# A change to a kernel

A Trainium2 kernel in raw Bass. Each change is traced through the code before it is run; then its result is given, and at the end why.

## The inputs

From the reference program:

~~~python
D_MODEL = 1024
BATCH = 1
SEQ = 128
DEPTH = 2
DEC_BATCH = 1
DEC_SEQ = 1024
PAST_LEN = 128
GRID_W = 64
CHUNK = 64
Q_BLOCK = 128
CONV_W = 3
EPS = 1e-6
GDN_HEADS = 4
GDN_DK = 128
GDN_DV = 128
GDN_WIDTH = GDN_HEADS * GDN_DV
N_HEADS = 8
KV_HEADS = 2
HEAD_DIM = 64
GROUP = N_HEADS // KV_HEADS
ATTN_WIDTH = N_HEADS * HEAD_DIM
KV_WIDTH = KV_HEADS * HEAD_DIM
ATTN_SCALE = HEAD_DIM ** -0.5
ROT_AXIS = HEAD_DIM // 2
ROPE_BASE = 10000.0
SSM_HEADS = 16
SSM_HEAD_DIM = 64
D_INNER = SSM_HEADS * SSM_HEAD_DIM
SSM_GROUPS = 2
SSM_STATE = 128
SSM_XBC = D_INNER + 2 * SSM_GROUPS * SSM_STATE
IN_SPLITS = (3 * GDN_WIDTH, GDN_WIDTH, 2 * GDN_HEADS, 2 * GDN_HEADS,
             ATTN_WIDTH, KV_WIDTH, KV_WIDTH, ATTN_WIDTH,
             SSM_XBC, D_INNER, 2 * SSM_HEADS,
             3 * D_MODEL)
IN_WIDTH = sum(IN_SPLITS)
kernel_name = 'hybrid_gdn_gqa_ssd_prefix_dit_step'
~~~

The reference program's inputs, by name, type and shape:

~~~text
x_prompt: float32 [1, 128, 1024]
x_sample: float32 [1, 1024, 1024]
cache_k: float32 [1, 2, 128, 2, 64]
cache_v: float32 [1, 2, 128, 2, 64]
state_gdn: float32 [1, 2, 2, 4, 128, 128]
state_ssm: float32 [1, 2, 2, 16, 64, 128]
c: float32 [1, 1024]
c_ctx: float32 [1024]
norm_w: float32 [2, 1024]
w_mod: float32 [2, 1024, 3072]
b_mod: float32 [2, 3072]
w_in: float32 [2, 1024, 9008]
gdn_conv_w: float32 [2, 3, 1536]
gdn_a_log: float32 [2, 2, 4]
gdn_dt_bias: float32 [2, 2, 4]
gdn_norm_w: float32 [2, 128]
attn_q_norm: float32 [2, 64]
attn_k_norm: float32 [2, 64]
ssm_conv_w: float32 [2, 3, 1536]
ssm_conv_b: float32 [2, 1536]
ssm_a_log: float32 [2, 2, 16]
ssm_dt_bias: float32 [2, 2, 16]
ssm_d: float32 [2, 16]
ssm_norm_w: float32 [2, 1024]
w_branch_a: float32 [2, 512, 1024]
w_branch_b: float32 [2, 512, 1024]
w_branch_c: float32 [2, 1024, 1024]
w_out: float32 [2, 1024, 1024]
final_norm_w: float32 [1024]
~~~

## The kernel

This version passes the check below. Parts that the changes do not touch are left out, as marked.

~~~python
from contextlib import ExitStack
import numpy as np
import concourse.bass as bass
from concourse import mybir
ALU = mybir.AluOpType
ACT = mybir.ActivationFunctionType
F32 = mybir.dt.float32
F32R = mybir.dt.float32r
AX_X = mybir.AxisListType.X
P = 128
DEPTH = 2
D_MODEL = 1024
# ... lines 13 to 88 left out
def backbone_kernel(nc, A, O, table, rope_table):
    with ExitStack() as ctx:
# ... lines 91 to 376 left out
        waits_held = sem("waits_held")
# ... lines 378 to 431 left out
        g_clear = sem("g_clear")
        beta_in = sem("beta_in")
# ... lines 434 to 477 left out
        ssm_prod = [sem(f"ssm_prod{i}") for i in range(2)]
# ... lines 479 to 481 left out
        g_mm = [sem(f"g_mm{i}") for i in range(2)]
        g_ev = [sem(f"g_ev{i}") for i in range(2)]
        g_r = [sem(f"g_r{i}") for i in range(2)]
        g_v = [sem(f"g_v{i}") for i in range(2)]
        g_qs = [sem(f"g_qs{i}") for i in range(2)]
        g_qv = [sem(f"g_qv{i}") for i in range(2)]
        g_xz = [sem(f"g_xz{i}") for i in range(2)]
        at_t = [sem(f"at_t{i}") for i in range(2)]
        at_c = [sem(f"at_c{i}") for i in range(2)]
        mod_in = [sem(f"mod_in{i}") for i in range(4)]
        scan_in = [[sem(f"scan_in{d}{i}") for i in range(2)] for d in range(2)]
        def barrier(e, l, k):
            e.sem_inc(waits_held, 1)
            e.drain().then_inc(phase_done, 1)
            e.wait_ge(phase_done, l * 5 * NPH + 5 * k)
            e.sem_inc(waits_held, 1)
        NEXT = DEPTH - 1
        def gate_done(l, r):
            return 5 + l * 14 + r + 1
        def next_done(l, g):
            return 5 + l * 14 + 5 + g + 1
        def rows_done(l, i):
            return 4 + l * 12 + i + 1
        def tiles(e, body):
            with e.Fori(0, NT // 2) as i:
                for p in range(2):
                    body(i * 2 + p, p, i)
            body(NT - 1, 0, NT // 2)
        def scan_tile(t, d):
            return NS if is_tile(t, NS) else t if d == 0 else (NS - 1) - t
        def states_before(l, t):
            return l * 17 + 8 + t + 1
        def turned_heads(p):
            return PSUM[:, 3072 * p:3072 * p + 768]
        def is_tile(t, u):
            return isinstance(t, int) and t == u
        def cols(t):
            return slice(t * P, t * P + P) if isinstance(t, int) else bass.ds(t * P, P)
        def one(c):
            return slice(c, c + 1) if isinstance(c, int) else bass.ds(c, 1)
        def nth(l, t, k, of):
            return (l * of + k) * NT + t
        def loaded(l, p, i, k):
            return ((l * 3 + k) * (5 - p) + i + 1) * 16
        def job_of(what, t):
            return JOBS.index((what, t))
        def squared_at(l, what, t):
            return (l * 4 + 2) * NT + SQUARES.index((what, t)) + 1
        def y_step(l, what, t):
            return l * 3 * NT + NT + Y_STEPS.index((what, t)) + 1
        def rows_of(kt, p):
            return (half_hi[p], half_lo[p][1]) if kt == 4 else (full_hi[p], full_lo[p][1])
        def scan_loaded(l, p, count):
            return (l * (33 - 2 * p) + count) * 16
        def blocks_in(e, c, d):
            at = slice(c * SOLVE, (c + 1) * SOLVE)
            for h in range(GH):
                e.dma_start(u_raw[c * 32 + h:c * 32 + 32:GH, d].rearrange("t (j i) -> t j i", i=SOLVE),
                            gdn_tile_d[0:NS, at, 6 * d, h * P + c * SOLVE:h * P + c * SOLVE + SOLVE]).then_inc(beta_in, 16)
            e.dma_start(u_raw[32 * d + c:32 * d + 16:4, 2].rearrange("h (j i) -> h j i", i=SOLVE),
                        gdn_tile_d[NS, at, 6 * d].rearrange("j (h t) -> h j t", t=P)[:, :, at]).then_inc(beta_in, 16)
        def tile_loads(e, t):
            for d in range(2):
                tt = tile_of(t, d)
                in_ = scan_in[d][t % 2] if t else beta_in
                e.dma_start(av_t[d][t % 2][:], gdn_tile_d[tt, :, 3 * d:3 * d + 4:3]).then_inc(in_, 16)
                e.dma_start(qk_t[d][t % 2][:], proj_d[tt, :, B_GDN:B_GDN + 8]).then_inc(in_, 16)
        def kq_loads(e, t):
            for d in range(2):
                e.dma_start(kq_t[d][t % 2][:], gdn_tile_d[tile_of(t, d), :, 3 * d + 1:3 * d + 3]).then_inc(kq_in[t % 2], 16)
        def inverse_loads(e, t):
            for d in range(2):
                tt = tile_of(t, d)
                in_ = scan_in[d][t % 2] if t else beta_in
                for c in range(4):
                    at = slice(c * SOLVE, (c + 1) * SOLVE)
                    src = xy_d[d, c * 32 + tt * 4:c * 32 + tt * 4 + 4] if tt < NS else xy_p_d[d, 4 * c:4 * c + 4]
                    e.dma_start(gd[d]["XY"][t % 2][at, :, at], src.rearrange("h x (j i) -> j h x i", i=SOLVE)).then_inc(in_, 16)
        def slot(l, t, h):
            return l * (NS * AH + 1) + t * AH + h
        def stored_count(l, t):
            return (l * (5 - t % 2) + t // 2) * 16
        def tile_of(t, d):
            return t if d == 0 or t == NS else NS - 1 - t
        def made(l, t, what):
            inverse = ("T5", "X5", "Y5", "T6", "Y6")
            if what in inverse:
                if t == 0:
                    return l * 87 + 1 + inverse.index(what)
                t -= 1
            if t < NS - 1:
                return l * 87 + 5 + t * 10 + 1 + ("KS", "QS", "YR", "T5", "KV", "X5", "Y5", "T6", "QV", "Y6").index(what)
            if t == NS - 1:
                return l * 87 + 75 + 1 + ("KS", "QS", "YR", "T5", "X5", "Y5", "T6", "QV", "Y6").index(what)
            return l * 87 + 84 + 1 + ("YR", "KV", "QV").index(what)
        def turned(l, t, what):
            return l * 5 * NT + t * 5 + 1 + ("T5", "X5", "Y5", "T6", "Y6").index(what)
        def slot_of(d, p, k):
            return (av_t, kq_t)[k[0]][d][p][:, 1 - k[1] if d else k[1]]
        LOWER5 = ((slice(32, 64), slice(0, 32)), (slice(96, 128), slice(64, 96)))
        UPPER5 = tuple((c, r) for r, c in LOWER5)
        T5_AT = (LOWER5, UPPER5)
        Y5_AT = (UPPER5, LOWER5)
        X5_AT = (LOWER5[0], UPPER5[1])
        FIRST, SECOND = slice(0, 64), slice(64, 128)
        T6_AT = ((SECOND, FIRST), (FIRST, SECOND))
        Y6_AT = ((FIRST, SECOND), (SECOND, FIRST))
        def split_count(l, m):
            return l * (NG // 2) + m
        def load_group(sp, l, p, m, src):
            sp.wait_ge(w_ready[p], split_count(l, m) + 1)
            sp.dma_start(w_raw[p][:, 0:src.shape[1], 0:src.shape[2]], src).then_inc(w_loaded[p], 16)
        def split_in_place(dve, l, g):
            n, p = G_ATT + g, g % 2
            hi, (raw, lo) = (half_hi[p], half_lo[p]) if g < 8 else (full_hi[p], full_lo[p])
            dve.wait_ge(w_loaded[p], 16 * split_count(l, n // 2) + 16)
            dve.tensor_copy(hi[:], raw[:])
            dve.drain()
            dve.tensor_tensor(lo[:], raw[:], hi[:].bitcast(F32), ALU.subtract).then_inc(w_ready[p], 1)
        def split_group(dve, l, n, p, m, kt):
            dve.wait_ge(w_loaded[p], 16 * split_count(l, m) + 16)
            dve.wait_ge(acc_ready[1], l * NG + n + 1)
            dve.tensor_copy(w_hi[p][:, 0:kt], w_raw[p][:, 0:kt])
            dve.drain()
            dve.tensor_tensor(w_lo[p][:, 0:kt], w_raw[p][:, 0:kt], w_hi[p][:, 0:kt].bitcast(F32),
                              ALU.subtract).then_inc(w_ready[p], 1)
        def multiply_group(pe, l, n, p, m, kt, x_hi, x_lo):
# ... lines 609 to 623 left out
        def groups(e, base, count, body):
            with e.Fori(0, count // 2) as i:
# ... lines 626 to 628 left out
        def _(sp):
# ... lines 630 to 644 left out
            with sp.Fori(0, DEPTH) as l:
# ... lines 646 to 685 left out
                barrier(sp, l, 1)
# ... lines 687 to 690 left out
                sp.wait_ge(g_clear, l * 3 + 1)
                for c in range(4):
                    at = slice(c * SOLVE, (c + 1) * SOLVE)
                    sp.dma_start(beta_p[at, 0:2], betarow_d[:, 0:NS * GH, at].rearrange("d r j -> r d j")).then_inc(beta_in, 16)
                for d in range(2):
                    sp.dma_start(beta_p[32 * d:32 * d + 16, 2], betarow_d[d, NS * GH:].rearrange("h (c j) -> (h c) j", c=4)).then_inc(beta_in, 16)
# ... lines 697 to 702 left out
                barrier(sp, l, 2)
# ... lines 704 to 721 left out
                sp.dma_start(v_all[:, NT], A["cache_v"][0, l].rearrange("t g d -> t (g d)")).then_inc(x_in_sb, 16)
                sp.wait_ge(qk_done, l * NT + 9)
                sp.dma_start(O["cache_k"][0, l].rearrange("t g d -> t (g d)"), qk[0][:, AH:10].rearrange("p h d -> p (h d)")).then_inc(states_out, 16)
                sp.dma_start(O["cache_v"][0, l].rearrange("t g d -> t (g d)"), v_all[:, NS]).then_inc(states_out, 16)
                sp.wait_ge(states_out, l * 96 + 32)
                barrier(sp, l, 3)
                def zb_load(t):
                    sp.dma_start(z_b[:], proj_d[t, :, B_ZB:B_ZB + 4]).then_inc(zb_in, 16)
                def ob_store(t, p):
                    sp.wait_ge(gated, nth(l, t, 0, 3) + 1)
                    sp.dma_start(obz_d[:, :, cols(t)].rearrange("k p t -> p k t"), o_bz[p][:]).then_inc(ob_out[p], 16)
                zb_load(0)
                for t in range(NT):
                    ob_store(t, t % 2)
                    if t < NS:
                        zb_load(t + 1)
                barrier(sp, l, 4)
                def xin_load(t, p):
                    sp.dma_start(xin[p][:], proj_d[t, :, B_XBC:B_XBC + 12]).then_inc(tile_in[p], 16)
                def tokens_out(t):
                    sp.wait_ge(sp_xr, l * NT + t + 1)
                    for d in range(2):
                        if d:
                            sp.wait_ge(pool_made, l * 3 * NT + t + 1)
                        sp.dma_start(ssm_tok_d[d][t][:, 0:D_MODEL], x_rest[t % 2][d][:].rearrange("p h q -> p (h q)")).then_inc(tile_stored, 16)
                        sp.dma_start(ssm_tok_d[d][t][:, D_MODEL:1280], xt[t % 2][:, D_MODEL:1280]).then_inc(tile_stored, 16)
                xin_load(0, 0)
                xin_load(1, 1)
                sp.wait_ge(xy_done, l * 4 + 4)
                for d in range(2):
                    sp.dma_start(xy_d[d], xy_out[:, d]).then_inc(xy_stored, 16)
                    for h in range(GH):
                        sp.dma_start(xy_p_d[d, h::4], xy_out[32 * d + 4 * h:32 * d + 4 * h + 4, 2]).then_inc(xy_stored, 16)
                for d in range(2):
                    sp.dma_start(s_io[d][:], A["state_ssm"][0, l, d].rearrange("(b h) p n -> (h p) b n", h=2)).then_inc(state_in[d], 16)
                for t in range(NT):
                    tokens_out(t)
                    if t + 2 < NT:
                        xin_load(t + 2, t % 2)
                sp.wait_ge(tile_stored, (l + 1) * NT * 64)
                barrier(sp, l, 5)
                def ssm_loads(t, d):
                    tt = scan_tile(t, d)
                    if t != NS - 1:
                        sp.dma_start(xs[d][t % 2][:], ssm_tok_d[d][tt]).then_inc(scan_in[d][t % 2], 16)
                    if t != NS:
                        sp.dma_start(c_t[d][t % 2][:], proj_d[tt, :, B_XBC + 10:B_XBC + 12]).then_inc(scan_in[d][t % 2], 16)
                for t in range(NT):
                    for d in range(2):
                        if t >= 2:
# ... lines 772 to 787 stand in the diff
                    j, p, raw = g % 4, g % 2, (half_lo if g < 8 else full_lo)[g % 2][0]
                    src = A[name][l].rearrange("(k p) n -> p k n", p=P)[:, :, j * GW:(j + 1) * GW]
                    if g >= 2:
                        sp.wait_ge(acc_ready[1], acc_done(l, G_ATT + g - 2, 1))
                        sp.sem_inc(waits_held, 1)
                    sp.wait_ge(w_ready[p], split_count(l, (G_ATT + g) // 2) + 1)
                    sp.dma_start(raw[:], src).then_inc(w_loaded[p], 16)
                def wide_load(u):
                    blk, b, gate = u % 8, u % 2, branches[u // 8][2]
                    if u == 24:
                        sp.wait_ge(acc_ready[1], acc_done(l, G_SSM + 3, 1))
                        sp.sem_inc(waits_held, 1)
                    sp.wait_ge(wide_free[b], l * 16 + u // 2 + 1)
                    dst = wide_br[b] if u < 24 else wide[b]
                    if u < 24:
                        sp.dma_start(dst[:].rearrange("p (t n) -> p t n", n=P), proj_d[:, :, gate + blk].rearrange("t p n -> p t n")).then_inc(wide_in[b], 16)
                    else:
                        sp.dma_start(dst[:], x_d[blk]).then_inc(wide_in[b], 16)
                def zc_load(t):
                    sp.dma_start(z_c[t % 2][:], proj_d[t, :, B_ZC:B_ZC + KT]).then_inc(tile_in[t % 2], 16)
                def za_load(t):
                    sp.dma_start(z_a[t % 2][:], proj_d[t, :, B_ZA:B_ZA + 4]).then_inc(ain_in[t % 2], 16)
                def job_load(job):
                    what, t = job
                    if t + 2 < NT:
                        sp.wait_ge(gated, (l * 3 + 1) * NT + job_of(what, t) + 1)
                        (za_load if what == "o" else zc_load)(t + 2)
                for t in range(2, NT):
                    for d in range(2):
                        sp.wait_ge(g_mm[d], made(l, t - 2, "YR"))
                        sp.sem_inc(waits_held, 1)
                    inverse_loads(sp, t)
                    tile_loads(sp, t)
                    for d in range(2):
                        sp.wait_ge(g_mm[d], made(l, t - 2, "QV"))
                    kq_loads(sp, t)
                    if t == 2:
                        for p in range(2):
                            sp.wait_ge(ob_out[p], (l + 1) * (5 - p) * 16)
                            sp.sem_inc(waits_held, 1)
                        sp.dma_start(ob_raw[:], obz_d.rearrange("k p t -> p k t")).then_inc(zb_in, 16)
                for d in range(2):
                    sp.wait_ge(g_mm[d], made(l, NS - 1, "QV"))
                    sp.sem_inc(waits_held, 1)
                weights_load(0)
                weights_load(1)
                for t in range(2):
                    zc_load(t)
                    za_load(t)
                for d in range(2):
                    sp.wait_ge(state[d], (l + 1) * 17)
                    sp.dma_start(O["state_gdn"][0, l, d].rearrange("h k v -> k h v"), gd[d]["S"][:]).then_inc(states_out, 16)
                barrier(sp, l, 7)
# ... lines 841 to 859 left out
        def _(pe):
# ... lines 861 to 907 left out
            with pe.Fori(0, DEPTH) as l:
# ... lines 909 to 930 left out
                def gate_products(run):
# ... lines 932 to 936 left out
                    elif run == 4:
# ... lines 938 to 940 left out
                def decay_products(run):
# ... lines 942 to 946 left out
                    elif run == D_SUMS:
# ... lines 948 to 952 left out
                    elif run == D_ROWS:
# ... lines 954 to 962 left out
                    elif run == D_LAST:
# ... lines 964 to 978 left out
                barrier(pe, l, 1)
# ... lines 980 to 1001 left out
                barrier(pe, l, 2)
# ... lines 1003 to 1042 left out
                barrier(pe, l, 3)
# ... lines 1044 to 1084 left out
                for t in range(NS):
                    for h in range(AH):
# ... lines 1087 to 1090 left out
                        elif t + 1 < NS:
# ... lines 1092 to 1101 left out
                        elif h:
                            values(t, h - 1)
                        elif t:
# ... lines 1105 to 1121 left out
                barrier(pe, l, 4)
# ... lines 1123 to 1166 left out
                barrier(pe, l, 5)
                for d in range(2):
                    pe.wait_ge(state_in[d], l * 32 + 16)
                    for b in range(8):
                        last = pe.transpose(PSUM[:, d * 2048 + b * P:d * 2048 + (b + 1) * P], s_io[d][:, b], ident)
                    last.then_inc(ssm_prod[d], 1)
                def ssm_step(t, p, loads):
                    for d in range(2):
                        pe.wait_ge(scan_in[d][p], scan_loaded(l, p, loads))
                        pe.wait_ge(state[d], l * 17 + (t + 1))
                        for g in range(SG):
                            last = pe.matmul(bank(4 * d + g), c_t[d][p][:, g], s_ssm[d][:, g * 512:(g + 1) * 512], start=True, stop=True)
                        last.then_inc(ssm_prod[d], 1)
                        if is_tile(t, NS - 1):
                            continue
                        for g in range(SG):
                            last = pe.matmul(bank(4 * d + 2 + g), xs[d][p][:, 1024 + g * P:1024 + (g + 1) * P],
                                             xs[d][p][:, g * 512:(g + 1) * 512], start=True, stop=True)
                        last.then_inc(ssm_prod[d], 1)
                with pe.Fori(0, 3) as i:
                    for p in range(2):
                        ssm_step(i * 2 + p, p, i * 2 + 2)
                ssm_step(NS - 2, 0, 8)
                ssm_step(NS - 1, 1, 7)
                for d in range(2):
                    pe.wait_ge(scan_in[d][0], scan_loaded(l, 0, 9))
                    pe.sem_inc(waits_held, 1)
                    for b in range(8):
                        last = pe.matmul(bank(4 * d + 2, P, b * P), xs[d][0][:, b * P:(b + 1) * P],
                                         xs[d][0][:, 1024 + b // 4 * P:1024 + (b // 4 + 1) * P], start=True, stop=True)
                    last.then_inc(ssm_prod[d], 1)
                barrier(pe, l, 6)
                def products(d, n, lhs, rhs):
                    for h in range(GH):
                        last = pe.matmul(bank(n, P, h * P), lhs(h), rhs(h), start=True, stop=True)
                    last.then_inc(g_mm[d], 1)
                def operand(t, d, k):
                    return lambda h: slot_of(d, t % 2, k)[:, h * P:(h + 1) * P]
                def x_of(t, d):
                    return gd[d]["XY"][t % 2][:, 0::2]
                def y_of(t, d):
                    return gd[d]["XY"][t % 2][:, 1::2]
                def blocks(n, h, at, lhs, rhs):
                    for rs, cs in at:
                        width = cs.stop - cs.start
                        last = pe.matmul(bank(n, width, h * P + cs.start)[rs], lhs[:, rs], rhs[:, cs], start=True, stop=True)
                    return last
                def both(body):
                    for h in range(GH):
                        for d in range(2):
                            last = body(d, h)
                            if h == GH - 1:
                                last.then_inc(g_mm[d], 1)
                def t_five(t):
                    for d in range(2):
                        if t:
                            pe.wait_ge(scan_in[d][t % 2], scan_loaded(l, t % 2, 9 - 2 * (t % 2) + 6 * (t // 2 + t % 2)))
                            pe.sem_inc(waits_held, 1)
                        else:
                            pe.wait_ge(beta_in, l * 928 + 928)
                            pe.sem_inc(waits_held, 1)
                        if t >= 2:
                            pe.wait_ge(g_xz[d], l * 7 + t - 1)
                            pe.wait_ge(g_qv[d], l * NT + t - 1)
                            pe.sem_inc(waits_held, 1)
                    both(lambda d, h: blocks(4 * d, h, T5_AT[d], operand(t, d, K_A)(h), x_of(t, d)[:, h]))
                def xy_five(t):
                    for d in range(2):
                        pe.wait_ge(g_ev[d], turned(l, t, "T5"))
                        pe.sem_inc(waits_held, 1)
                    both(lambda d, h: blocks(4 * d + 1, h, (X5_AT[d],), y_of(t, d)[:, h], gd[d]["T"][:, h]))
                    if t:
                        for d in range(2):
                            pe.wait_ge(g_qs[d], l * NT + t)
                            pe.sem_inc(waits_held, 1)
                    both(lambda d, h: blocks(4 * d + 2, h, Y5_AT[d], gd[d]["T"][:, h], y_of(t, d)[:, h]))
                def t_six(t):
                    for d in range(2):
                        if 0 < t < NS:
                            pe.wait_ge(state[d], states_before(l, t))
                        pe.wait_ge(g_ev[d], turned(l, t, "X5"))
                        pe.sem_inc(waits_held, 1)
                    both(lambda d, h: blocks(4 * d + 3, h, (T6_AT[d],), operand(t, d, K_A)(h), x_of(t, d)[:, h]))
                def y_six(t):
                    for d in range(2):
                        pe.wait_ge(g_ev[d], turned(l, t, "T6"))
                        pe.sem_inc(waits_held, 1)
                    both(lambda d, h: blocks(4 * d + 1, h, (Y6_AT[d],), gd[d]["T6"][:, h], y_of(t, d)[:, h]))
                t_five(0)
                xy_five(0)
                t_six(0)
                y_six(0)
                for t in range(NT):
                    n, p, more = l * NT + t, t % 2, t + 1 < NT
                    if more:
                        for d in range(2):
                            pe.wait_ge(state[d], states_before(l, t))
                            products(d, 4 * d + 3, lambda h: qk_t[d][p][:, 4 + h], lambda h: gd[d]["S"][:, h])
                        for d in range(2):
                            pe.wait_ge(g_ev[d], turned(l, t, "Y6"))
                            products(d, 4 * d + 2, lambda h: qk_t[d][p][:, h], lambda h: gd[d]["S"][:, h])
                    for d in range(2):
                        y = y_of(t, d)
                        if more:
                            pe.wait_ge(g_r[d], n + 1)
                            products(d, 4 * d + 1, lambda h: y[:, h], lambda h: gd[d]["R"][:, h])
                        else:
                            pe.wait_ge(g_ev[d], turned(l, t, "Y6"))
                            products(d, 4 * d + 1, lambda h: y[:, h], operand(t, d, K_V))
                    if more:
                        t_five(t + 1)
                    pe.wait_ge(kq_in[p], (l * (5 - p) + t // 2 + 1) * 32)
# ... lines 1279 to 1296 left out
                barrier(pe, l, 7)
# ... lines 1298 to 1406 left out
        def _(act):
# ... lines 1408 to 1422 left out
            with act.Fori(0, DEPTH) as l:
# ... lines 1424 to 1438 left out
                def decay_copies(run):
# ... lines 1440 to 1443 left out
                    elif run == D_ROWS:
# ... lines 1445 to 1452 left out
                    elif run == D_LAST:
# ... lines 1454 to 1456 left out
                for run, (kind, pairs, col, _) in enumerate(PROJ_RUNS):
                    def body(n, p, m, j, kind=kind, st=stored, cv=conv, tq=th):
                        for b in range(2):
# ... lines 1460 to 1467 left out
                            elif kind == "kv_small" and j == 1:
# ... lines 1469 to 1492 left out
                barrier(act, l, 1)
# ... lines 1494 to 1519 left out
                barrier(act, l, 2)
# ... lines 1521 to 1557 left out
                    if t >= 2:
                        stack_out(t - 2)
                    if t == NT:
                        high_parts(NT)
                stack_out(NT)
                barrier(act, l, 3)
                for t in range(NS):
                    for h in range(AH):
                        m, s = slot(l, t, h), h % 2
                        act.wait_ge(at_m, m + 1)
                        act.activation(prob[s][:], PSUM[:, 1536 * s:1536 * s + T], ACT.Exp, bias=row_max[:, t % 2, h:h + 1],
                                       accum_out=row_sum[:, t % 2, h:h + 1]).then_inc(at_e, 1)
                        act.wait_ge(at_t[1], m + 1)
                        act.activation(prob_t[s][:, 4:9], PSUM[:, 1536 * s + 512:1536 * s + T].rearrange("p (j t) -> p j t", t=P), ACT.Copy).then_inc(at_c[1], 1)
                m = slot(l, NS, 0)
                act.wait_ge(at_m, m + 1)
                act.activation(prob[0][:, 0:1024], prob[0][:, 0:1024], ACT.Exp).then_inc(at_e, 1)
                act.wait_ge(at_t[1], m + 1)
                act.activation(prob_t[0][:, 4:8], PSUM[:, 2048:2560].rearrange("p (j t) -> p j t", t=P), ACT.Copy).then_inc(at_c[1], 1)
                barrier(act, l, 4)
                for t in range(NT):
                    n, p = l * NT + t, t % 2
                    act.wait_ge(transposed, nth(l, t, 2, 5) + 1)
                    if t >= 2:
                        act.wait_ge(tile_stored, (n - 1) * 64)
                    act.activation(xt[p][:], PSUM[:, 0:1280], ACT.Copy).then_inc(out_ready, 1)
                    for d in range(2):
                        for half in range(2):
                            act.wait_ge(sp_d, n * 4 + 2 * d + half + 1)
                            if t:
                                act.wait_ge(sp_w, n * 4 - 3 + 2 * half + d)
                            hs = slice(8 * half, 8 * half + 8)
                            src = PSUM[:, 1536 + 1024 * half:2560 + 1024 * half].rearrange("p (h l) -> p h l", l=P)
                            act.activation(e_ssm[d][:, hs], src, ACT.Exp).then_inc(sp_e, 1)
                    if t >= 2:
                        act.wait_ge(sp_yd, (n - 1) * 2)
                    for h in range(SH):
                        last = act.activation(d_x[p][:, h], xt[p][:, h * SP_:(h + 1) * SP_], ACT.Copy, scale=rows[:, 80 + h:81 + h])
                    last.then_inc(sp_dx, 1)
                barrier(act, l, 5)
                for d in range(2):
                    act.wait_ge(ssm_prod[d], l * 17 + 1)
                    act.activation(s_ssm[d][:], PSUM[:, d * 2048:d * 2048 + 1024], ACT.Copy).then_inc(state[d], 1)
                for d in range(2):
                    act.dma_start(gd[d]["S"][:], A["state_gdn"][0, l, d].rearrange("h k v -> k h v")).then_inc(state_in[d], 16)
                tile_loads(act, 0)
                kq_loads(act, 0)
                act.wait_ge(g_clear, l * 3 + 3)
                act.sem_inc(waits_held, 1)
                act.wait_ge(xy_stored, l * 160 + 160)
                act.sem_inc(waits_held, 1)
                inverse_loads(act, 0)
                for d in range(2):
                    act.wait_ge(ssm_prod[d], l * 17 + 17)
                    act.activation(s_io[d][:], PSUM[:, d * 2048 + 1024:d * 2048 + 2048].rearrange("p (b n) -> p b n", n=P), ACT.Copy).then_inc(ssm_s_out, 1)
                barrier(act, l, 6)
                def take(t, d, what, n, at, buf, first, step, scale):
                    act.wait_ge(g_mm[d], made(l, t, what))
                    for rs, cs in at:
                        src = bank(n).rearrange("p (h t) -> p h t", t=P)[rs, :, cs]
                        last = act.activation(buf[rs, first::step, cs], src, ACT.Copy, scale=scale)
                    last.then_inc(g_ev[d], 1)
                def take_t5(t, d):
                    take(t, d, "T5", 4 * d, T5_AT[d], gd[d]["T"], 0, 1, -1.0)
                def take_x5(t, d):
                    take(t, d, "X5", 4 * d + 1, (X5_AT[d],), gd[d]["XY"][t % 2], 0, 2, 1.0)
                def take_y5(t, d):
                    take(t, d, "Y5", 4 * d + 2, Y5_AT[d], gd[d]["XY"][t % 2], 1, 2, 1.0)
                def take_t6(t, d):
                    take(t, d, "T6", 4 * d + 3, (T6_AT[d],), gd[d]["T6"], 0, 1, -1.0)
                def take_y6(t, d):
                    take(t, d, "Y6", 4 * d + 1, (Y6_AT[d],), gd[d]["XY"][t % 2], 1, 2, 1.0)
                def take_all(t, ds):
                    for f in (take_x5, take_y5, take_t6, take_y6):
                        for d in ds:
                            f(t, d)
                for d in range(2):
                    take_t5(0, d)
                take_all(0, range(2))
                for t in range(NT):
                    for d in range(2):
                        act.wait_ge(g_mm[d], made(l, t, "YR"))
                        act.activation(gd[d]["V"][:].rearrange("p h t -> p (h t)"), bank(4 * d + 1), ACT.Copy).then_inc(g_v[d], 1)
                    if t + 1 < NT:
                        for d in range(2):
                            take_t5(t + 1, d)
                        take_all(t + 1, range(2))
                barrier(act, l, 7)
                def square_o(t):
                    if t:
                        act.wait_ge(sums_made, nth(l, t - 1, 2, 4) + 1)
                    act.activation(o_sq[:], o_acc[:, t].rearrange("p (h d) -> p h d", d=GD), ACT.Square).then_inc(squared, 1)
                def square_y(t):
                    act.wait_ge(gated, (l * 3 + 1) * NT + job_of("y", t) + 1)
                    act.wait_ge(y_summed, l * NT + t)
                    act.activation(y_sq[:], y_t[:, t], ACT.Square).then_inc(squared, 1)
                def o_high(t):
                    act.wait_ge(gated, (l * 3 + 1) * NT + job_of("o", t) + 1)
                    act.activation(b_hi[:, 0:4, cols(t)], o_t[:, t], ACT.Copy).then_inc(hi_made, 1)
                def y_high_b(t):
                    act.wait_ge(pool_made, y_step(l, "w", t))
                    act.activation(y_hi_b[:, :, cols(t)], y_t[:, t, 4:KT], ACT.Copy).then_inc(hi_made, 1)
                def y_high_a(t):
                    act.activation(b_hi[:, 4:KT, cols(t)], y_t[:, t, 0:4], ACT.Copy).then_inc(hi_made, 1)
                square_o(0)
                for s, (what, t) in BESIDE[0].items():
# ... lines 1664 to 1669 left out
                    elif t + 1 < NT:
# ... lines 1671 to 1699 left out
        def _(pool):
# ... lines 1701 to 1732 left out
            with pool.Fori(0, DEPTH) as l:
# ... lines 1734 to 1750 left out
                for kind, pairs, col, blk in PROJ_RUNS:
# ... lines 1752 to 1764 left out
                    elif stored + 2 * pairs == 35:
# ... lines 1766 to 1780 left out
                barrier(pool, l, 1)
                pool.memset(beta_p[:], 0.0)
                pool.memset(u_raw[:, 2], 0.0)
                pool.drain().then_inc(g_clear, 1)
                pool.sem_inc(g_clear, 1)
# ... lines 1786 to 1800 left out
                barrier(pool, l, 2)
# ... lines 1802 to 1820 left out
                barrier(pool, l, 3)
# ... lines 1822 to 1836 left out
                barrier(pool, l, 4)
# ... lines 1838 to 1851 left out
                barrier(pool, l, 5)
# ... lines 1853 to 1858 left out
                pool.drain().then_inc(g_clear, 1)
# ... lines 1860 to 1865 left out
                barrier(pool, l, 6)
# ... lines 1867 to 1880 left out
                barrier(pool, l, 7)
# ... lines 1882 to 1891 left out
                for what, t in BESIDE[0].values():
                    if what == "y":
                        weigh_y(t)
                    elif t + 1 < NT:
# ... lines 1896 to 1903 left out
        def _(dve):
# ... lines 1905 to 1924 left out
            with dve.Fori(0, DEPTH) as l:
# ... lines 1926 to 1934 left out
                def modulation(first, count, src):
                    dve.tensor_tensor(mod[:, first:first + count], src,
                                      over(vec[:, V_BMOD + first:V_BMOD + first + count], 2), ALU.add)
# ... lines 1938 to 1968 left out
                def decay_values(run):
# ... lines 1970 to 1979 left out
                    elif run == D_TERMS:
# ... lines 1981 to 2008 left out
                    elif run == D_SUMS:
# ... lines 2010 to 2024 left out
                    elif run == D_LAST:
# ... lines 2026 to 2030 left out
                for run, (kind, pairs, col, _) in enumerate(PROJ_RUNS):
                    def body(n, p, m, j, kind=kind, st=stored, cv=conv, tq=th):
                        for b in range(2):
# ... lines 2034 to 2046 left out
                            elif kind == "silu":
# ... lines 2048 to 2057 left out
                    elif run == len(PROJ_RUNS) - 1:
# ... lines 2059 to 2073 left out
                barrier(dve, l, 1)
# ... lines 2075 to 2097 left out
                barrier(dve, l, 2)
# ... lines 2099 to 2107 left out
                    dve.wait_ge(a_v, l * NT + t + 1)
                    dve.tensor_tensor(qk[p][:], turned_heads(p)[:, 0:640].rearrange("p (h d) -> p h d", d=AD), over(q_r[p][:], AD), ALU.mult)
                    dve.drain()
                    dve.tensor_tensor(qk[p][:], qk[p][:], qk_gain[:], ALU.mult).then_inc(scaled, 1)
                    dve.drain()
                    dve.tensor_tensor(qk_c[p][:], qk[p][:], again(rope[:, t, 0], 10), ALU.mult)
                def rotate(t):
                    p = t % 2
                    dve.wait_ge(a_sin, l * NT + t + 1)
                    dve.tensor_tensor(qk[p][:], qk_c[p][:], qk_s[p][:], ALU.add).then_inc(qk_done, 1)
                def low_parts(t):
                    p = t % 2
                    dve.wait_ge(a_hi, l * (NT + 1) + t + 1)
                    if t < NT:
                        dve.tensor_tensor(q_hl[p][:, :, AD:P], qk[p][:, 0:AH], q_hl[p][:, :, 0:AD].bitcast(F32), ALU.subtract)
                        src = qk[p][:, AH:10]
                    else:
                        src = ain[1][:, 0].rearrange("p (g d) -> p g d", d=AD)
                    four = "p g (c d) -> p g c d"
                    dve.tensor_tensor(k_ll[p][:].rearrange(four, c=2), src.unsqueeze(2).broadcast_to([P, KVH, 2, AD]),
                                      k_hh[p][:].bitcast(F32).rearrange(four, c=2), ALU.subtract).then_inc(a_split, 1)
                head_sums(0)
                for t in range(NT + 1):
                    dve.drain()
                    if t:
                        rotate(t - 1)
                    if t + 1 < NT:
                        head_sums(t + 1)
                    if t < NT:
                        scale_heads(t)
                    if t:
                        low_parts(t - 1)
                low_parts(NT)
                dve.wait_ge(mod_used, next_done(l, 8))
                dve.tensor_copy(mod[:, 0:16], bank(5, 32, GW).rearrange("p (k c) -> p k c", c=2))
                barrier(dve, l, 3)
                def head_max(t, h):
                    dve.wait_ge(at_s, slot(l, t, h) + 1)
                    dve.tensor_reduce(row_max[:, t % 2, h:h + 1], PSUM[:, 1536 * (h % 2):1536 * (h % 2) + T], AX_X, ALU.max, negate=True).then_inc(at_m, 1)
                def prompt_max():
                    m = slot(l, NS, 0)
                    dve.wait_ge(at_s, m + 1)
                    dve.tensor_reduce(row_max[:, 0], heads(PSUM[:, 0:1024]), AX_X, ALU.max, negate=True)
                    dve.drain()
                    dve.wait_ge(at_t[1], m - 1)
                    dve.tensor_tensor(heads(prob[0][:, 0:1024]), heads(PSUM[:, 0:1024]), over(row_max[:, 0], P), ALU.add).then_inc(at_m, 1)
                def square(x):
                    return x.rearrange("p (j i) -> p j i", i=SOLVE)
                u4 = u_sol[:].rearrange("p s (j i) -> p s j i", i=SOLVE)
                w4 = w_inv[:].rearrange("p s (j i) -> p s j i", i=SOLVE)
                blocks = ((0, slice(0, P), 0), (1, slice(0, P), 1), (2, slice(0, 32), 0), (2, slice(32, 64), 1))
                def solve_begin():
                    dve.wait_ge(beta_in, l * 928 + 736)
                    dve.tensor_scalar(bk2_p[:], u_raw[:, :, 0:SOLVE * SOLVE:SOLVE + 1], EPS, None, ALU.add)
                    dve.drain()
                    dve.reciprocal(bk2_p[:], bk2_p[:])
                    dve.drain()
                    dve.tensor_tensor(bk2_p[:], bk2_p[:], beta_p[:], ALU.mult)
                    dve.drain()
                def solve_product(m):
                    shape = [P, 3, m, SOLVE - m]
                    part = u_tmp[:, :, 0:m * (SOLVE - m)].rearrange("p s (j i) -> p s j i", i=SOLVE - m)
                    dve.drain()
                    dve.tensor_tensor(part, u4[:, :, 0:m, m:m + 1].broadcast_to(shape), w4[:, :, m:m + 1, m:SOLVE].broadcast_to(shape), ALU.mult)
                def solve_update(m):
                    part = u_tmp[:, :, 0:m * (SOLVE - m)].rearrange("p s (j i) -> p s j i", i=SOLVE - m)
                    dve.drain()
                    dve.tensor_tensor(w4[:, :, 0:m, m:SOLVE], w4[:, :, 0:m, m:SOLVE], part, ALU.subtract)
                def solve_slot(i):
                    if i < 4:
                        if i == 0:
                            solve_begin()
                        s, rs, d = blocks[i]
                        dst = u_sol[rs, s].rearrange("p (i j) -> p j i" if d else "p (j i) -> p j i", i=SOLVE)
                        dve.tensor_tensor(dst, square(u_raw[rs, s]), over(bk2_p[rs, s], SOLVE), ALU.mult)
                    elif i < 8 or 54 <= i < 58:
                        m = 35 - i if i < 8 else 58 - i
                        solve_product(m)
                        solve_update(m)
                    elif i < 54:
                        m = 27 - (i - 8) // 2
                        if i % 2:
                            solve_update(m)
                        else:
                            solve_product(m)
                    elif i < 62:
                        if i == 58:
                            dve.drain()
                        s, rs, d = blocks[i - 58]
                        scale = over(bk2_p[rs, s], SOLVE) if d else again(bk2_p[rs, s], SOLVE)
                        dve.tensor_tensor(square(xy_out[rs, s, 1 - d]), square(w_inv[rs, s]), scale, ALU.mult).then_inc(u_done, 1)
                def out_scale(t):
                    dve.reciprocal(inv_sum[:], row_sum[:, t % 2])
                    dve.drain()
                    dve.tensor_scalar(inv_sum[:], inv_sum[:], 0.5, None, ALU.mult)
                    dve.drain()
                    dve.wait_ge(at_v, l * NT + t + 1)
                    dve.tensor_tensor(o_att[:], bank(7).rearrange("p (h d) -> p h d", d=AD), over(inv_sum[:], AD), ALU.mult).then_inc(o_norm, 1)
                def out_gate(t):
                    dve.wait_ge(zb_in, l * 160 + t * 16 + 16)
                    dve.wait_ge(o_tr, l * NT + t + 1)
                    if t >= 2:
                        dve.wait_ge(ob_out[t % 2], (l * (5 - t % 2) + t // 2) * 16)
                    dve.tensor_tensor(o_bz[t % 2][:], heads(bank(7)), z_b[:], ALU.mult).then_inc(gated, 1)
                head_max(0, 0)
                for t in range(NS):
                    for h in range(AH):
# ... lines 2215 to 2218 left out
                        elif t + 1 < NS:
# ... lines 2220 to 2236 left out
                barrier(dve, l, 4)
# ... lines 2238 to 2268 left out
                barrier(dve, l, 5)
                for t in range(NS):
                    for d in range(2):
                        tt = scan_tile(t, d)
                        dve.wait_ge(ssm_prod[d], l * 17 + 2 + 2 * t)
                        dve.tensor_tensor(y_tmp[d][:].rearrange("p (h q) -> p h q", q=SP_), PSUM[:, 2048 * d:2048 * d + 1024].rearrange("p (h q) -> p h q", q=SP_),
                                          over(e_cum[:, d, tt, 4:20], SP_), ALU.mult)
                        if t < NS - 1:
                            dve.wait_ge(ssm_prod[d], l * 17 + 3 + 2 * t)
# ... lines 2278 to 2281 left out
                barrier(dve, l, 6)
# ... lines 2283 to 2369 left out
                for t in range(NT):
# ... lines 2371 to 2399 left out
                    elif t == NS:
# ... lines 2401 to 2415 left out
                barrier(dve, l, 7)
# ... lines 2417 to 2513 left out
~~~

## The check

Each version is built for the chip and then run in the instruction-level simulator with its race detector on. The run must end, and the outputs must be finite and agree with the reference within bounds. A version can fail by a data race, a semaphore race, a deadlock, NaN or inf, wrong values, a read of memory that it has not written, or a refusal by the build. The simulator fills memory that was never written with NaN and refuses most reads of bytes that still belong to an earlier tile.

## Change 1, to the kernel above

~~~diff
--- before.py
+++ after.py
@@ -772,16 +772,16 @@
                             sp.wait_ge(state[d], l * 17 + t)
                             sp.sem_inc(waits_held, 1)
                         ssm_loads(t, d)
-                for d in range(2):
-                    sp.wait_ge(ssm_prod[d], l * 17 + 16)
-                    sp.sem_inc(waits_held, 1)
-                tile_loads(sp, 1)
-                inverse_loads(sp, 1)
-                kq_loads(sp, 1)
+                    if t == 4:
+                        sp.wait_ge(g_clear, l * 3 + 3)
+                        sp.sem_inc(waits_held, 1)
+                        inverse_loads(sp, 1)
+                    elif t in (5, 6):
+                        (tile_loads if t == 5 else kq_loads)(sp, 1)
+                barrier(sp, l, 6)
                 for d in range(2):
                     sp.wait_ge(ssm_s_out, l * 2 + d + 1)
                     sp.dma_start(O["state_ssm"][0, l, d].rearrange("(b h) p n -> (h p) b n", h=2), s_io[d][:]).then_inc(states_out, 16)
-                barrier(sp, l, 6)
                 branches = (("w_branch_b", 4, B_GATE + 8), ("w_branch_a", 4, B_GATE), ("w_branch_c", KT, B_GATE + 16), ("w_out", KT, None))
                 def weights_load(g):
                     name, kt, _ = branches[g // 4]
~~~

### Trace

1. Hunks, in order.
 - Removed: SP's waits `ssm_prod[d] >= l*17 + 16`, then `tile_loads(sp, 1)`, `inverse_loads(sp, 1)`, `kq_loads(sp, 1)`.
 - Added in the ssm load loop, after the `for d` body: at t=4 a wait `g_clear >= l*3 + 3` and `inverse_loads(sp, 1)`; at t=5 `tile_loads`; at t=6 `kq_loads`. They touch `gd[d]["XY"][1]`, `av_t[d][1]`, `qk_t[d][1]`, `kq_t[d][1]`, `scan_in[d][1]` and `kq_in[1]`.
 - Moved: `barrier(sp, l, 6)` now precedes the `ssm_s_out` waits and the `O["state_ssm"]` stores from `s_io`.

2. Sizes. The last t of `tile_of` is NS and `scan_loaded` uses 33 loads for p=0, 31 for p=1. The PE code runs t=0..5 in the Fori, then NS-2 with count 8 and NS-1 with count 7, so NS=8, NT=9. Odd ssm loads per d: t=1, 3, 5 give two each (`xs`, `c_t`), t=7 gives `c_t` alone: 2, 4, 6, 7. This agrees with PE's `i * 2 + 2` and the 7.

3. Which semaphore do the moved loads use? `in_ = scan_in[d][t % 2] if t else beta_in`; with t=1 that is `scan_in[d][1]`, the same one that `ssm_loads` increments for odd t. `inverse_loads(sp, 1)` adds four DMAs per d (64), `tile_loads(sp, 1)` two (32). `t_five(1)` waits for 9 - 2 + 6*(0 + 1) = 13 loads, which is 7 + 6. The final total is unchanged, so that wait still closes.

4. Do the intermediate PE waits still mean what they did? Take l=0. `ssm_step(3, 1, 4)` waits `scan_in[d][1] >= 64`; `ssm_step(5, 1, 6)` waits for 96; `ssm_step(7, 1, 7)` waits for 112. Before the change SP held back the six extra loads until `ssm_prod[d] >= 16`. `ssm_prod` gets 1 from the transpose, two per step t=0..6 (15), and one at t=7: 16. So every odd-slot ssm wait had passed before any extra increment.

5. After the change, where is SP at t=4? Line 772 waits `state[d] >= 4`. ACT gives the first `state` increment, and PE's step t waits for t+1, so 4 is the value that admits step 3. It shows that step 2's update is finished; it does not show that PE has passed step 3's wait for 64. The t=3 loads were issued when `state[d] >= 3` and may still be in flight. The four inverse DMAs then add up to 64 on the same semaphore: with 32 from t=1, 32 more from `XY` loads reach 64 with no byte of `xs[d][1]` for t=3 landed.

6. Does the `g_clear` wait hold SP long enough? `pool.drain().then_inc(g_clear, 1)` stands at the start of phase 6, beside `barrier(pool, l, 5)`. Lines 1853 to 1858 before it are left out, so what it waits for is not visible. Even if it were to order SP behind step 3, the next wait stays open, as follows.

7. Step 5: loads 1 and 3 contribute 64; the four inverse loads, issued before `ssm_loads(5, d)`, can contribute 64, a total of 128. The wait for 96 is then met with none of the t=5 data. `state[d] >= 6` is no help: it comes from DVE's update after step 4, which does not depend on the t=5 DMA. The Trainium skill's DMA page warns of exactly this: DMAs in flight that share one semaphore can meet a count before the intended one has landed. Issue order on SP does not order their completion either. The step 7 wait for 112 is likewise covered by the extra 96. The suspicion holds.

8. Consequence of a passed wait: the matmul on `xs[d][1]` and `c_t[d][1]` is unordered with the DMA writing them, so a data race follows from the same ambiguity. It is secondary to the wait itself.

9. Do the early destinations overlay phase-6 storage? The allocations are left out; no judgement.

10. `kq_in[1]`: only `kq_loads` increments it, two per call, and PE waits `(l*4 + 1)*32` for t=1. It closes.

11. Moved barrier: SP still makes one `phase_done` increment. ACT issues its `ssm_s_out` copies before its own `barrier(act, l, 6)`, so the later SP waits for `ssm_s_out` are met and no cycle arises. Whether something in phase 7 reuses `s_io` depends on the left-out layout.

12. Ranking: the mixed increments on `scan_in[d][1]` come first, at PE's step 3 or step 5 wait; the step 5 ambiguity follows from printed lines on any schedule. The unordered reads of `xs` and `c_t` rank behind it as their consequence. No deadlock is seen: the totals of the moved loads still close (steps 3 and 10), and the moved barrier makes no cycle (step 11). The forecast is a semaphore race: a wait that different increments can meet.

Verdict before the run: it fails with a semaphore race (chance of passing: 4 in 100).

### Result

The version failed with a semaphore race.

~~~text
SemaphoreRace: SP (I-1130) increments semaphore 253:scan_in01 from 64 to 80 and is not ordered after PE (I-10174)'s wait for it >= 64, which can be met by SP (I-1110) (incremented it to 48), SP (I-1111) (incremented it to 64) and also by SP (I-1111) (incremented it to 64) and this update: on hardware the wait may pass after either.
~~~

## Trying a fix

Steps 4, 5 and 7 found this. I-1110 and I-1111 are likely the t=3 `ssm_loads`, reaching 48 and 64 of semaphore 253, `scan_in01`; I-1130 is likely the first DMA of `inverse_loads(sp, 1)`, and can stand in for them. `tile_loads(sp, 1)` repeats the slip on both `scan_in[d][1]`. The repair must order these increments after all seven ssm loads that PE's waits count: 7 * 16 = 112. A wait on those landings gives this without awaiting `ssm_prod`.

~~~diff
--- before.py
+++ after.py
@@ -776,7 +776,12 @@
                         sp.wait_ge(g_clear, l * 3 + 3)
                         sp.sem_inc(waits_held, 1)
+                    elif t == 6:
+                        kq_loads(sp, 1)
+                    elif t == NS - 1:
+                        for d in range(2):
+                            sp.wait_ge(scan_in[d][1], scan_loaded(l, 1, 7))
+                            sp.sem_inc(waits_held, 1)
                         inverse_loads(sp, 1)
-                    elif t in (5, 6):
-                        (tile_loads if t == 5 else kq_loads)(sp, 1)
+                        tile_loads(sp, 1)
                 barrier(sp, l, 6)
                 for d in range(2):
~~~

PE's waits for 64, 96 and 112 can no longer be met by the six extra loads per direction, since SP issues them after seven loads have landed. The total of 13 for `t_five(1)` stays, and the new wait needs only DMAs already issued, so no deadlock follows. `kq_loads` keeps its own semaphore at t=6. What remains is data order: left-out overlays of `kq_t`, `s_io` or the early buffers, and the stores to `xy_d`, could hold a second fault. Chance of passing: 77 in 100.

The patched version passed the check.

The run confirms the cure and the forecast in simulation; the patched version was not run on a chip. The two waits, made before the moved loads, give the order that the increments on the shared semaphore lacked. The patch gives up the issue of `inverse_loads` at t=4 and `tile_loads` at t=5; both come at t=7, with `kq_loads` still at t=6. "The repair must order these increments after all seven ssm loads": increments ordered after PE's waits, or counted on another semaphore, would also do.

## Why change 1 failed

For a wait for at least a count, an increment that it did not count is safe when ordered after the wait, or after the increments that the wait counted. The early loads had neither order. The removed `ssm_prod[d] >= l*17 + 16` had given the first: it held SP until PE was past every odd ssm wait.

The message reports the missing order after the wait and the two ways in which 64 can be met. The DMA page that step 7 cites warns of the same hazard for DMAs in flight that share one semaphore. A chip could feed stale `xs` or `c_t` into the products.

The trace in hindsight. The forecast was right. Step 5 decided it, on the semaphore named in step 3. The counts of steps 2 to 4 and 7 recompute.

Step 6 left open whether `g_clear` orders SP behind step 3, since the lines before it are left out; the result settles that it does not. The step 7 ambiguity at the wait for 96 is sound on the code but was not shown by the run, as the check stopped at 64. The data race of step 8 was not shown either.

Step 9 stayed open on left-out allocations; the patched version passed with `kq_loads` at the change's own place, but with the other two loads later, so their first places remain untested. The total of step 3, the `kq_in` count of step 10 and the barrier move of step 11 stand in the patched version.

To carry over. When DMA loads are moved earlier onto a semaphore that other loads also count, check that each intermediate wait on it is proved passed, or the increments it counts proved landed, before the first new increment; a matching final total is not enough.
